# A change to a kernel

A Trainium2 kernel in raw Bass. Each change is traced through the code before it is run; then its result is given, and at the end why.

## The inputs

From the reference program:

~~~python
D_MODEL = 2048
BATCH = 1
SEQ = 512
DEPTH = 1
DEC_BATCH = 8
DEC_SEQ = 4
PAST_LEN = 4096
PAGE_SIZE = 128
MIX_A = D_MODEL // 2
MIX_B = D_MODEL - MIX_A
GDN_HEADS = 8
GDN_DK = MIX_A // GDN_HEADS
GDN_DV = MIX_A // GDN_HEADS
QK_W = GDN_HEADS * GDN_DK
QKV_W = 2 * QK_W + GDN_HEADS * GDN_DV
CONV_W = 4
CHUNK = 64
POOL_WINDOWS = (2, 4, 8, 16)
POOL_GROUPS = len(POOL_WINDOWS)
POOL_CH = MIX_B // POOL_GROUPS
POOL_BUF = max(POOL_WINDOWS) - 1
N_MEM = 256
X_HEADS = 4
X_HEAD_DIM = D_MODEL // X_HEADS
EPS = 1e-6
COL_ZA = QKV_W
COL_A = COL_ZA + GDN_HEADS * GDN_DV
COL_B = COL_A + GDN_HEADS
COL_U = COL_B + GDN_HEADS
COL_ZB = COL_U + MIX_B
IN_COLS = COL_ZB + MIX_B
kernel_name = "hymba_gdn_pool_memxattn_step"
_drawn_inputs = setup_inputs
def setup_inputs(seed: int = 0) -> dict:
    key = jax.random.key(seed)
    ks = jax.random.split(key, 26)
    f32 = jnp.float32
    n_l = DEPTH
    def nrm(k, shape, scale):
        return jax.random.normal(k, shape, f32) * scale
    def gain(k, shape):
        return 1.0 + 0.02 * jax.random.normal(k, shape, f32)
    dt = jnp.exp(jax.random.uniform(ks[11], (n_l, GDN_HEADS), f32, math.log(1e-3), math.log(1e-1)))
    dt_bias = dt + jnp.log(-jnp.expm1(-dt))
    a_log = jnp.log(jax.random.uniform(ks[12], (n_l, GDN_HEADS), f32, 1.0, 16.0))
    return {
        "x_prompt": nrm(ks[0], (BATCH, SEQ, D_MODEL), 1.0),
        "x_sample": nrm(ks[1], (DEC_BATCH, DEC_SEQ, D_MODEL), 1.0),
        "mem_prompt": nrm(ks[2], (BATCH, N_MEM, D_MODEL), 1.0),
        "cache_mem_k": nrm(ks[3], (n_l, DEC_BATCH, N_MEM, X_HEADS, X_HEAD_DIM), 1.0),
        "cache_mem_v": nrm(ks[4], (n_l, DEC_BATCH, N_MEM, X_HEADS, X_HEAD_DIM), 1.0),
        "state_delta": nrm(ks[5], (n_l, DEC_BATCH, GDN_HEADS, GDN_DK, GDN_DV), 0.1),
        "state_conv": nrm(ks[6], (n_l, DEC_BATCH, CONV_W - 1, QKV_W), 1.0),
        "state_pool": nrm(ks[7], (n_l, DEC_BATCH, POOL_BUF, MIX_B), 1.0),
        "norm_mix": gain(ks[8], (n_l, D_MODEL)),
        "w_in": nrm(ks[9], (n_l, D_MODEL, IN_COLS), D_MODEL ** -0.5),
        "conv_w": nrm(ks[10], (n_l, CONV_W, QKV_W), CONV_W ** -0.5),
        "a_log": a_log,
        "dt_bias": dt_bias,
        "gdn_norm": gain(ks[13], (n_l, GDN_DV)),
        "pool_w": nrm(ks[14], (n_l, POOL_GROUPS, POOL_CH, POOL_CH), POOL_CH ** -0.5),
        "pool_scale": gain(ks[15], (n_l, MIX_B)),
        "w_out": nrm(ks[16], (n_l, D_MODEL, D_MODEL), D_MODEL ** -0.5),
        "norm_mem": gain(ks[17], (n_l, D_MODEL)),
        "norm_cross": gain(ks[18], (n_l, D_MODEL)),
        "w_cq": nrm(ks[19], (n_l, D_MODEL, D_MODEL), D_MODEL ** -0.5),
        "w_ck": nrm(ks[20], (n_l, D_MODEL, D_MODEL), D_MODEL ** -0.5),
        "w_cv": nrm(ks[21], (n_l, D_MODEL, D_MODEL), D_MODEL ** -0.5),
        "w_co": nrm(ks[22], (n_l, D_MODEL, D_MODEL), D_MODEL ** -0.5),
        "norm_final": gain(ks[23], (D_MODEL,)),
    }
def setup_inputs(seed=0):
    import zlib
    import numpy as np
    out = dict(_drawn_inputs(seed))
    spreads = {}
    factors = {'gdn_norm': 7.543,
     'pool_scale': 8.0,
     'norm_mem': 2.824,
     'norm_cross': 8.0,
     'norm_final': 2.868}
    for name, (base, spread) in spreads.items():
        noise = np.random.default_rng([zlib.crc32(name.encode()), seed]).standard_normal(out[name].shape)
        drawn = base * np.exp(spread * noise) if base else spread * noise
        out[name] = jnp.asarray(drawn.astype(out[name].dtype))
    for name, factor in factors.items():
        out[name] = (out[name] * factor).astype(out[name].dtype)
    return out
~~~

## The kernel

This version passes the check below. Parts that the changes do not touch are left out, as marked.

~~~python
from contextlib import ExitStack
import numpy as np
import concourse.bass as bass
from concourse import mybir
F32 = mybir.dt.float32
F32R = mybir.dt.float32r
ALU = mybir.AluOpType
ACT = mybir.ActivationFunctionType
AX_X = mybir.AxisListType.X
P = 128
D = 2048
KT = D // P
# ... lines 13 to 15 left out
TOK = SEQ + NS
HALF = TOK // 2
HEADS = 8
# ... lines 19 to 28 left out
NG = 4
BUF = 15
EPS = 1e-6
# ... lines 32 to 37 stand in the diff
USEG = BUF + NT
# ... lines 39 to 46 stand in the diff
C_INV = C_BM + NB
C_EPS = C_INV + NG * 16
C_LNQ = C_EPS + 1
NCONST = C_EPS + 2
C_REQ = NCONST
NCONST_ALL = C_REQ + NB * NS
G_MIX, G_MEM, G_CROSS, G_FINAL, G_GDN, G_POOL = 0, 16, 32, 48, 64, 65
NGAIN = 73
NCONV = 4 * NQKV
# ... lines 56 to 68 stand in the diff
    j, i = j[:NS], i[:, :NS]
    c[:NS, C_SINCL:C_SINCL + NS] = (i // NT == j // NT) & (i >= j)
    c[:NS, C_SSUB:C_SSUB + NS] = -1.0 * ((i // NT == j // NT) & (i > j))
    c[:NS, C_BM:C_BM + NB] = j // NT == np.arange(NB)[None, :]
    for g, w in enumerate(WINDOWS):
        c[:, C_INV + 16 * g:C_INV + 16 * g + 16] = 1.0 / np.minimum(w, np.arange(16) + 1)
    c[:, C_EPS] = EPS
    c[:, C_LNQ] = -0.5 * np.log(P)
    c[:, C_REQ:] = (np.arange(NS)[None, :] // NT == np.arange(NB)[:, None]).reshape(1, NB * NS)
    return c
class Reused:
    def __init__(self, sem, left_at):
# ... lines 81 to 86 stand in the diff
        def sem(name):
            return ctx.enter_context(nc.semaphore(name))
        def put(name, shape, dtype, at):
            return nc.alloc_sbuf_tensor_at(name, [P] + list(shape), dtype, offset=ARENA + 4 * at)
        def area(start, end):
            pos = [start]
            def take(name, shape, dtype=F32):
                n = int(np.prod(shape))
                o = put(name, shape, dtype, pos[0])
                pos[0] += -(-n // 8) * 8
                assert pos[0] <= end, (name, pos[0], end)
                return o
# ... lines 99 to 115 left out
        cst = keep("cst", [NCONST])
# ... lines 117 to 120 left out
        M_W = keep.pos[0]
        M_HIMIX = M_END - KT * TOK
        M_DELTA = M_W + 3400
        M_ROWS = M_END - 576
        ident = cst[:, C_ID:C_ID + P]
# ... lines 126 to 128 left out
        dk = ctx.enter_context(nc.psum_tensor("dk", [P, 4, 512], F32))
# ... lines 130 to 133 left out
        def at_least(eng, s, v):
            if not (isinstance(v, int) and v <= 0):
                if isinstance(s, Reused):
                    eng.wait_ge(s.sem, s.at(v))
                else:
                    eng.wait_ge(s, v)
# ... lines 140 to 173 left out
        def cast_high(act, stage, j, q):
# ... lines 175 to 181 left out
            act.activation(hi[q % 2][:], w[q][:], ACT.Copy).then_inc(hi_cast, 1)
        def split_low(dve, stage, j, q):
# ... lines 184 to 189 left out
            dve.tensor_tensor(lo[q][:], w[q][:], hi[q % 2][:].bitcast(F32), ALU.subtract).then_inc(lo_split, 1)
        def multiply(pe, stage, j, q, xh, xl, n_tok=TOK, steps=None):
            w = 4 * (FIRST[stage] + j) + q
            steps = steps or {}
            pe.wait_ge(lo_split, w + 1)
            at_least(pe, pj_read, 4 * FIRST["head"] - 4 if is_first(j) and stage == "head" and q == 0 else w - 1)
            parts = [(0, HALF), (HALF, HALF)] if n_tok == TOK else [(0, n_tok)]
# ... lines 197 to 208 stand in the diff
            return pj[:, 2 * (q % 2):2 * (q % 2) + 2, 0:HALF] if n_tok == TOK else pj[:, 2 * (q % 2), 0:n_tok]
        def halves(x):
            return x.rearrange("p (b n) -> p b n", b=2)
        hm_hi = put("hm_hi", [KT, MEM], F32R, M_B)
        hm_lo = put("hm_lo", [KT, MEM], F32R, M_B + KT * MEM)
        vrow = put("vrow", [2, P], F32, M_A)
        scrow = put("scrow", [QKV], F32, M_W)
        sct = put("sct", [3, HEADS, NB, 3], F32, M_END - 3 * HEADS * NB * 3)
        take = area(M_W, M_END - 576)
# ... lines 218 to 236 left out
        def x_stats(act, n, src, rows):
# ... lines 238 to 241 left out
            xs, o = (xsm, 4) if n == 1 else (xst, 0)
# ... lines 243 to 251 left out
        def x_scale(dve, n, src, rows):
            xs, o = (xsm, 4) if isinstance(n, int) and n == 1 else (xst, 0)
# ... lines 254 to 256 left out
            dve.tensor_scalar(xs[0:rows, :], src[0:rows, :], stat[0:rows, o + 2:o + 3], None, ALU.mult).then_inc(x_scaled, 1)
# ... lines 258 to 264 left out
        def x_take_high(act, c, slot, part, dst, lo, rows, g0):
            act.wait_ge(x_turned, c + 1)
            for m in range(4):
                k = 4 * part + m
                a = act.activation(dst[:, k, bass.ds(lo, rows)], dk[:, slot % 3, m * rows:(m + 1) * rows], ACT.Copy,
                                   scale=gain[:, g0 + k:g0 + k + 1])
# ... lines 271 to 342 left out
        def pe_mem(pe):
# ... lines 344 to 348 left out
                def step(pe):
                    if c < 2:
                        pe.wait_ge(x_scaled, c + 1)
                    x_turn(pe, (xst, xsm)[c % 2], c, c, c // 2, P)
                return step
            def turn(j, b):
                def step(pe):
                    if b == 0:
                        pe.wait_ge(x_loaded, 16 * (j + 1))
                    if b == 4:
                        pe.wait_ge(x_scaled, j + 2)
                    x_turn(pe, xin[0] if b < 4 else xst, 8 * j + b, b + 2, b % 4, x_block(j))
                return step
            def turn_keys(g, i):
                def step(pe):
                    pe.wait_ge(pj_read, 4 * g + 4)
                    at_least(pe, kts_ready, 2 * g + i)
                    for d in range(2):
                        for m in range(2):
                            mm = pe.transpose(dk[:, 3, d * MEM + m * P:d * MEM + (m + 1) * P],
                                              mst[:, m, (2 * i + d) * P:(2 * i + d + 1) * P], ident)
                    mm.then_inc(m_turned, 1)
# ... lines 371 to 380 left out
            for j in range(MEM_GROUPS):
                for q in range(4):
                    steps = {}
                    if j == 0:
                        pe.wait_ge(x_bank, 2 * q + 2)
                        if q < 3:
                            steps = {2: [turn_mem(2 * q + 2)], 7: [turn_mem(2 * q + 3)]}
                    if 1 <= j <= 5:
                        steps = {3: [turn(j, 2 * q)], 9: [turn(j, 2 * q + 1)]}
# ... lines 390 to 473 left out
        ecol_ready = sem("ecol_ready")
        hw = low_area("hw", [4, 3])
        hc = low_area("hc", [4, 5])
        comp = low_area("comp", [CH + 1, BLK])
        xs = low_area("xs", [CH + 1, BLK])
        xt = low_area("xt", [CH + 1, BLK])
        take = area(M_DELTA, M_ROWS)
# ... lines 481 to 483 left out
        betab = take("betab", [TOK])
# ... lines 485 to 497 stand in the diff
        zs = take("zs", [TOK])
# ... lines 499 to 502 left out
        rs_s = take("rs_s", [P])
# ... lines 504 to 516 stand in the diff
            return x.unsqueeze(1).to_broadcast([P, CH, P])
        (row_ready, row_stored, row_loaded, s0_loaded, hw_ready, hc_ready, ext_state, ext_turned, st_ready, st_stored,
# ... lines 519 to 521 left out
        (qk_silu, vz_silu, sq_done, ssq_done, ln_done, rn_done, d_ready, d_exp, eg_ready, kq_normed, qg_ready,
         dmi_ready, db_ready, kk_done, at_ready, lt_ready, u_ready, kd_ready, v_turned, vb_ready) = (
            sem(n) for n in (
                "qk_silu", "vz_silu", "sq_done", "ssq_done", "ln_done", "rn_done", "d_ready", "d_exp", "eg_ready",
                "kq_normed", "qg_ready", "dmi_ready", "db_ready", "kk_done", "at_ready", "lt_ready",
                "u_ready", "kd_ready", "v_turned", "vb_ready"))
        tt_done, t_next = sem("tt_done"), sem("t_next")
        t0_done, t_ready, ltm_ready, p1_done, p1_ready, tu_done, u_next = (
# ... lines 530 to 535 stand in the diff
         rt_turned, rs_ready, vns_done, vns_ready, vx_ready, os_done, os_ready, s0_scaled, sup_done, s0_new,
# ... lines 537 to 546 left out
        take = area(M_W + 4096, M_W + 8192)
# ... lines 548 to 551 left out
        take = area(M_B, M_B + 10 * TOK)
# ... lines 553 to 591 left out
            def step(ins):
                na[0] += 1
                ins.then_inc(rowa, 1)
                act.wait_ge(rowa, ACT_ROWS_BEFORE[q] + na[0])
# ... lines 596 to 614 left out
            def step(ins):
                rd[0] += 1
                ins.then_inc(rowd, 1)
                dve.wait_ge(rowd, rd[0])
# ... lines 619 to 700 left out
            def step(pe):
                pe.wait_ge(ecol_ready, 3 * h + q + 1)
                pe.transpose(pj[0:3, 2 * (q % 2), 0:P], ext[:, SEQ:SEQ + 3], ident)
                pe.transpose(pj[0:24, 2 * (q % 2), P:2 * P], ecol[:].rearrange("p b j -> p (b j)"), ident).then_inc(ext_turned, 1)
            return step
        def act_st(act, h, q):
# ... lines 707 to 709 left out
            act.activation(st[0:24, q, 1, :], pj[0:24, 2 * (q % 2), P:2 * P], ACT.Copy).then_inc(st_ready, 1)
# ... lines 711 to 728 left out
        def act_delta(act, n, q, cast, rows, late_take=lambda: None):
# ... lines 730 to 732 left out
            if q == 0:
# ... lines 734 to 740 left out
                act.activation(SQ[:], kq[:, 0:2], ACT.Square).then_inc(sq_done, 1)
# ... lines 742 to 752 left out
                act.activation(rn[:, 0:TOK], rn[:, 0:TOK], ACT.Exp, scale=-0.5)
                act.activation(rn[:, TOK:2 * TOK], rn[:, TOK:2 * TOK], ACT.Exp, scale=-0.5,
                               bias=cst[:, C_LNQ:C_LNQ + 1]).then_inc(rn_done, 1)
                act.wait_ge(d_ready, n + 1)
                act.activation(dd[:, 0, 0:SEQ], dd[:, 0, 0:SEQ], ACT.Exp)
                act.activation(ds_[S_, :], ds_[S_, :], ACT.Exp).then_inc(d_exp, 1)
# ... lines 759 to 774 stand in the diff
                act.wait_ge(vx_ready, n + 1)
# ... lines 776 to 780 left out
                act.activation(halves(rno), dk[:, 0:2, 0:HALF], ACT.Ln, scale=1.0 / P, bias=eps_col).then_inc(oln_done, 1)
                act.wait_ge(oln_done, n + 1)
# ... lines 783 to 793 stand in the diff
        def start_columns(eng):
            eng.tensor_copy(xs[:], cst[:, C_E16:C_E16 + BLK].unsqueeze(1).to_broadcast([P, CH + 1, BLK])).then_inc(sub_step, 1)
        def dve_delta(dve, n, q, split, conv):
            if q == 0:
                split()
# ... lines 799 to 807 left out
                dve.tensor_scalar(ds_[S_, :], gcb[S_, SEQ:TOK], hc[S_, 0, 4:5], 0.0, ALU.subtract, ALU.min).then_inc(d_ready, 1)
# ... lines 809 to 814 left out
            if q == 1:
                kk = dk[:, 0:2, :].rearrange("p b (c n) -> p (b c) n", n=2 * P)
                dve.wait_ge(kk_done, n + 1)
                dve.wait_ge(db_ready, n + 1)
# ... lines 819 to 833 stand in the diff
                dve.tensor_tensor(kd, dk[:, 3, :].rearrange("p (c n) -> p c n", c=CH),
                                  hc[:, 2, 0:4].unsqueeze(2).to_broadcast([P, CH, P]), ALU.mult)
                dve.tensor_scalar(kds[S_, :], dk[S_, 2, P:2 * P], hc[S_, 2, 4:5], None, ALU.mult).then_inc(kd_ready, 1)
                start_columns(dve)
                split()
                dve.wait_ge(rep_done, n + 1)
# ... lines 840 to 842 left out
                dve.tensor_tensor(vb, dk[:, 3, :].rearrange("p (c n) -> p c n", c=CH),
# ... lines 844 to 859 stand in the diff
                        dve.wait_ge(ks_done, 3 * n + c)
                        dve.scalar_tensor_tensor(rr[:], dk[:, 0, 0:P], hc[:, 3, c:c + 1], vb[:, c, :], ALU.mult,
                                                 ALU.add).then_inc(r_ready, 1)
# ... lines 863 to 878 left out
                    else:
                        dve.scalar_tensor_tensor(sst[:, c % 2, :], sst[:, (c + 1) % 2, :], gcb[:, c * P + P - 1:c * P + P],
                                                 dk[:, 2, 0:P], ALU.mult, ALU.add).then_inc(s_ready, 1)
# ... lines 882 to 884 left out
                dve.tensor_tensor(os_, qs_, dk[:, 2, P:P + NS], ALU.add).then_inc(os_ready, 1)
                dve.wait_ge(sup_done, n + 1)
                dve.wait_ge(s0_scaled, n + 1)
                dve.tensor_tensor(s0[:].rearrange("p (r b) n -> p r (b n)", r=2), s0[:].rearrange("p (r b) n -> p r (b n)", r=2),
                                  dk[:, 0:2, :], ALU.add).then_inc(s0_new, 1)
# ... lines 890 to 892 left out
                dve.scalar_tensor_tensor(o[:, 0:SEQ], dk[:, 3, :], g, rno[:, 0:SEQ], ALU.mult, ALU.mult)
# ... lines 894 to 903 stand in the diff
            dve.tensor_tensor(tmp.rearrange("p (b t) -> p b t", b=NB), ks[:, :, 0, :], sample3(gcb[:]), ALU.mult)
            dve.tensor_copy(qs_.rearrange("p (b t) -> p b t", b=NB), ks[:, :, 1, :]).then_inc(rt_step, 1)
            dve.wait_ge(rt_step, 2 * n + 1)
            dve.tensor_tensor(tmp, vs[:, SEQ:TOK], tmp, ALU.subtract).then_inc(rt_step, 1)
            dve.wait_ge(rt_step, 2 * n + 2)
            dve.tensor_tensor(rt, tmp, betab[:, SEQ:TOK], ALU.mult).then_inc(rt_ready, 1)
        def pool_delta(pool, n, q, old, last=lambda: None):
            if q != 2:
                last()
            if q == 0:
# ... lines 914 to 918 left out
                pool.wait_ge(db_ready, n + 1)
# ... lines 920 to 935 stand in the diff
                pool.wait_ge(s0_loaded, 16 * n + 16)
                pool.tensor_tensor(s0[:], s0[:], sample3(gcb[:])[:, :, NT - 1:NT].to_broadcast([P, NB, P]),
                                   ALU.mult).then_inc(s0_scaled, 1)
                pool.wait_ge(vns_ready, n + 1)
                pool.tensor_tensor(vx[S_, :, :], vns[S_, :].unsqueeze(1).to_broadcast([NS, NB, P]),
                                   cst[S_, C_BM:C_BM + NB].unsqueeze(2).to_broadcast([NS, NB, P]), ALU.mult).then_inc(vx_ready, 1)
                pool.wait_ge(rno_ready, n + 1)
                pool.tensor_tensor(rno, rno, zs[:], ALU.mult).then_inc(rz_ready, 1)
        def pe_delta(n):
            chunk = lambda x, c: x[:, c * P:(c + 1) * P]
            def norms(pe):
# ... lines 947 to 952 left out
            def gram(pe):
# ... lines 954 to 960 left out
                for c in range(CH):
                    mm = pe.transpose(chunk(dk[:, 3], c), chunk(kq[:, 0], c), ident)
                mm.then_inc(kk_done, 1)
            def replicate(pe):
                pe.wait_ge(own_ready, n + 1)
                pe.wait_ge(at_ready, n + 1)
# ... lines 967 to 1009 stand in the diff
                    pe.matmul(dk[:, 0, 0:P], chunk(kq[:, 0], c), sst[:, (c + 1) % 2, :], start=True, stop=True).then_inc(ks_done, 1)
                return step
            def v_new(c):
                def step(pe):
                    if c == 0:
                        pe.wait_ge(u_next, NLEV * n + NLEV)
                        pe.wait_ge(vb_ready, n + 1)
                        pe.wait_ge(qg_ready, n + 1)
                        pe.wait_ge(at_ready, n + 1)
                    else:
                        pe.wait_ge(r_ready, 3 * n + c)
                    pe.matmul(dk[:, 1, 0:P], uu[:, c, :], vb[:, 0, :] if c == 0 else rr[:], start=True, stop=True).then_inc(vn_done, 1)
                return step
            def state_o(c):
                def step(pe):
                    pe.wait_ge(vn_ready, 4 * n + c + 1)
                    if c == 1:
                        pe.wait_ge(rt_step, 2 * n + 1)
                    if c == 2:
                        pe.wait_ge(rs_ready, n + 1)
                    pe.matmul(dk[:, 2, 0:P], kd[:, c, :], vn[:], start=True, stop=True)
                    if c > 0:
                        pe.matmul(chunk(dk[:, 3], c), sst[:, (c + 1) % 2, :], chunk(kq[:, 2], c), start=True, stop=False)
                    pe.matmul(chunk(dk[:, 3], c), vn[:], at_[:, c, :], start=(c == 0), stop=True).then_inc(so_done, 1)
# ... lines 1034 to 1041 left out
            def sample_turn(pe):
                pe.wait_ge(rt_ready, n + 1)
                pe.wait_ge(s_ready, 4 * n + 2)
                pe.transpose(dk[S_, 2, P:2 * P], rt, ident).then_inc(rt_turned, 1)
# ... lines 1046 to 1057 left out
            def o_norm(pe):
                pe.wait_ge(o_squared, n + 1)
                pe.wait_ge(s0_new, n + 1)
# ... lines 1061 to 1072 stand in the diff
        EXT_AT = {1: 8, 2: 12, 3: 4}
        def delta_steps(n):
            steps = [{}, {}, {}, {}]
            for (q, k), f in zip(PLACE, pe_delta(n)):
                steps[q].setdefault(k, []).append(f)
            return steps
        def sp_delta(sp, n, q):
            if q == 0:
# ... lines 1081 to 1083 left out
                for i, o in enumerate((gcb, betab)):
                    sp.dma_start(o[:], row_d[i, bass.ds(n, 1), :].to_broadcast([P, TOK])).then_inc(row_loaded, 16)
# ... lines 1086 to 1092 left out
        def loop_heads(eng, body, peel_last=False):
# ... lines 1094 to 1142 left out
        def dve_heads(dve):
            def body(h):
                for q in range(4):
                    def split():
                        split_low(dve, "head", h, q + 1)
                    def conv():
                        if q > 0:
                            dve_conv(dve, h, q - 1)
# ... lines 1151 to 1162 left out
        def pool_heads(pool):
            pool_rows(pool)
            def body(h):
                for q in range(4):
# ... lines 1167 to 1169 left out
                    if is_first(h):
# ... lines 1171 to 1176 stand in the diff
                    if is_first(h):
# ... lines 1178 to 1181 left out
        def pe_heads(pe):
            def body(h):
                steps = delta_steps(h - 1) if not is_first(h) else [{5: [pe_rows]}, {}, {}, {4: [pe_cols]}]
# ... lines 1185 to 1190 left out
        take = area(M_W, M_DELTA)
# ... lines 1192 to 1195 left out
        take = area(M_DELTA, M_HIMIX)
        pw = take("pw", [2, 2, P])
        take = area(M_ROWS, M_END)
# ... lines 1199 to 1365 left out
            def step(pe):
                pe.wait_ge(ucol_ready, 2 * g + i + 1)
                pe.transpose(pj[0:BUF, 2 * i, 0:P], ux[:, SEQ:SEQ + BUF], ident)
                pe.transpose(pj[0:NS, 2 * i, P:2 * P], ucol[:], ident).then_inc(ux_turned, 1)
            return step
        def pe_map(g):
            def step(pe):
                pe.wait_ge(d_tile, 2 * g + 2)
                pe.wait_ge(pw_loaded, 32 * g + 32)
                at_least(pe, ob_done, 2 * g)
                pe.wait_ge(oa_done, HEADS)
                for d in range(2):
                    for b in range(2):
                        for k in range(2):
                            mm = pe.matmul(dk[:, 2 * d + b, 0:HALF], pw[:, k, d, :], dpool[:, k, b * HALF:(b + 1) * HALF],
                                           start=(k == 0), stop=(k == 1))
                mm.then_inc(pooled, 1)
            return step
        def pe_pool(pe):
            def body(g):
                first = is_first(g)
                steps = delta_steps(HEADS - 1) if first else [{}, {}, {}, {}]
# ... lines 1388 to 1406 left out
        take = area(M_W, M_HIMIX)
# ... lines 1408 to 1443 left out
        def act_out(act):
            def body(j):
                for q in range(4):
# ... lines 1447 to 1452 left out
                    act.activation(a_hi[:, bass.ds(i, 1), :].rearrange("p o n -> p (o n)"), x2[q % 2][:], ACT.Copy,
                                   scale=gain[:, bass.ds(G_CROSS + i, 1)]).then_inc(h_high, 1)
# ... lines 1455 to 1498 left out
        def pe_out(pe):
            def split(m):
                return lambda pe: pe.wait_ge(mix_low, m)
            pe.wait_ge(ust_ready, 7)
            pe.wait_ge(mix_low, 2)
            for q in range(4):
                steps = {}
                if q == 0:
                    steps = {1: [pe_ux(NG - 1, 1)], 6: [pe_map(NG - 1)], 7: [split(3)], 13: [split(4)]}
# ... lines 1508 to 1613 left out
        take = area(M_W, M_END - 64 - 2 * NB * NS)
# ... lines 1615 to 1642 left out
        m4 = put("m4", [16], F32, M_END - 16)
# ... lines 1644 to 1657 stand in the diff
        exp_s = Reused(ln_done, HEADS)
        prt_ready = Reused(rn_done, HEADS)
        sv_high = Reused(d_exp, HEADS)
# ... lines 1661 to 1667 stand in the diff
        mx_done = Reused(at_ready, HEADS)
        nmax = Reused(u_ready, HEADS)
        prb_ready = Reused(kd_ready, HEADS)
        ptb_v = Reused(vb_ready, HEADS)
        cx_low = Reused(r_ready, 3 * HEADS)
# ... lines 1673 to 1675 left out
        def sp_attention(sp):
# ... lines 1677 to 1696 left out
            sp.wait_ge(sv_done.sem, sv_done.at(2))
# ... lines 1698 to 1702 left out
            sp.wait_ge(sv_done.sem, sv_done.at(5))
            load(values, 7, VALUES_AT)
            sp.wait_ge(sv_done.sem, sv_done.at(6))
# ... lines 1706 to 1837 left out
        def act_attention(act):
# ... lines 1839 to 1843 left out
            def exps(h):
                act.wait_ge(nmax.sem, nmax.at(h + 1))
                at_least(act, p_turned, h)
                for i in range(4):
                    a = act.activation(prb[:, i, :], scp(h)[:, i // 2, (i % 2) * 256:(i % 2) * 256 + 256], ACT.Exp,
                                       scale=col2[:, i:i + 1], bias=m4[:, 4 + i:5 + i], accum_out=m4[:, 8 + i:9 + i])
# ... lines 1850 to 1920 left out
        take = area(M_W + 6 * TOK + 64, M_END - 64)
# ... lines 1922 to 1953 left out
        def act_co(act):
            def body(j):
                for q in range(4):
# ... lines 1957 to 1959 left out
                    act.activation(xg[:, bass.ds(i, 1), :].rearrange("p o n -> p (o n)"), x2[q % 2][:], ACT.Copy,
                                   scale=gain[:, bass.ds(G_FINAL + i, 1)]).then_inc(xg_ready, 1)
# ... lines 1962 to 1971 left out
            for n in range(5):
                rows = P if n < 4 else NS
                for c in (0, 2):
                    act.wait_ge(y_turned.sem, y_turned.at(4 * n + c + 1))
                    at_least(act, y_stored[n % 2], 16 * (n // 2))
                    act.activation(yb[n % 2][0:rows, c * 512:(c + 1) * 512], pj[0:rows, c, :], ACT.Copy,
                                   scale=rs3[0:rows, n:n + 1]).then_inc(y_act, 1)
# ... lines 1979 to 2090 left out
~~~

## The check

Each version is built for the chip and then run in the instruction-level simulator with its race detector on. The run must end, and the outputs must be finite and agree with the reference within bounds. A version can fail by a data race, a semaphore race, a deadlock, NaN or inf, wrong values, a read of memory that it has not written, or a refusal by the build. The simulator fills memory that was never written with NaN and refuses most reads of bytes that still belong to an earlier tile.

## Change 1, to the kernel above

~~~diff
--- before.py
+++ after.py
@@ -32,6 +32,10 @@
 CH = SEQ // P
 LEVELS = 7
 BLK, L0 = 16, 4
+strip_rows = lambda r: min(4, BLK - 1 - 4 * r)
+strip_width = lambda r: BLK - 1 - 4 * r
+strip_size = lambda r: 5 * strip_rows(r) * strip_width(r)
+OWN_BANK = strip_size(0) + strip_size(2)
 CSEG = 3 + NT
 EXTN = 3 + SEQ + NB * CSEG
 YN = EXTN - 3
@@ -39,8 +43,9 @@
 UN = BUF + SEQ + NB * USEG
 NTILE = 128
 KW = 4
-C_ID, C_ONE, C_INCL, C_LEV = 0, 128, 256, 384
-C_SUB = C_LEV + (LEVELS - L0) * P
+C_ID, C_ONE, C_INCL, C_OWN, C_UP = 0, 128, 256, 384, 416
+T32 = 32
+C_SUB = C_UP + T32
 C_BLK, C_E16 = C_SUB + P, C_SUB + 2 * P
 C_SINCL = C_E16 + BLK
 C_SSUB, C_BM = C_SINCL + 32, C_SINCL + 64
@@ -56,13 +61,12 @@
 def constants():
     c = np.zeros((P, NCONST_ALL), np.float32)
     j, i = np.arange(P)[:, None], np.arange(P)[None, :]
-    def level(s, j, i):
-        return (i // (2 * s) == j // (2 * s)) & ((i // s) % 2 == 1) & ((j // s) % 2 == 0)
     c[:, C_ID:C_ID + P] = np.eye(P)
     c[:, C_ONE:C_ONE + P] = 1
     c[:, C_INCL:C_INCL + P] = i >= j
-    for n in range(L0, LEVELS):
-        c[:, C_LEV + (n - L0) * P:C_LEV + (n - L0 + 1) * P] = level(1 << n, j, i)
+    x = np.arange(T32)[None, :]
+    c[:, C_OWN:C_OWN + T32] = j % T32 // BLK == x // BLK
+    c[:, C_UP:C_UP + T32] = (j % T32 < BLK) & (x >= BLK)
     c[:, C_SUB:C_SUB + P] = -1.0 * ((i // BLK == j // BLK) & (i > j))
     c[:, C_BLK:C_BLK + P] = i // BLK == j // BLK
     c[:, C_E16:C_E16 + BLK] = j % BLK == np.arange(BLK)[None, :]
@@ -81,6 +85,9 @@
         self.sem, self.left_at = sem, left_at
     def at(self, v):
         return v + self.left_at
+class Tiles:
+    def __init__(self, wait, run):
+        self.wait, self.run = wait, run
 def build(nc, t):
     with ExitStack() as ctx:
         ARENA, ARENA_END = 16512, 229344
@@ -197,12 +204,16 @@
             for k in range(KT):
                 for m, (wt, x) in enumerate(((high[q % 2], xh), (high[q % 2], xl), (low[q], xh))):
                     for b, (o, n) in enumerate(parts):
+                        if m == 2 and b == len(parts) - 1:
+                            for step in steps.get(k, ()):
+                                if isinstance(step, Tiles):
+                                    step.wait(pe)
                         mm = pe.matmul(pj[:, 2 * (q % 2) + b, 0:n], wt[:, k, :], x(k, o, n),
                                        start=(k == 0 and m == 0), stop=(k == KT - 1 and m == 2))
                 if k == KT - 1:
                     mm.then_inc(tile_done, 1)
                 for step in steps.get(k, ()):
-                    step(pe)
+                    (step.run if isinstance(step, Tiles) else step)(pe)
         def tokens(x):
             return lambda k, o, n: x[:, k, o:o + n]
         def product(q, n_tok=TOK):
@@ -485,13 +496,21 @@
         dd = take("dd", [2, TOK])
         at_ = take("at", [CH, P])
         lt = take("lt", [CH, P])
-        ltm = take("ltm", [CH, P])
-        x1 = take("x1", [3, CH, P])
-        own_row = put("own_row", [CH + 1, BLK, BLK], F32, take.pos[0] - 2 * CH * P)
-        take("rep_end", [BLK * (CH + 1) * BLK - 2 * CH * P])
+        lt4 = take("lt4", [CH, T32])
+        t64 = take("t64", [CH, 2 * T32])
+        u32 = take("u32", [CH, T32])
+        uu = take("uu", [CH, P])
+        fold = take("fold", [CH, P])
+        take("sq_end", [2 * TOK - CH * P])
+        t32 = put("t32", [CH, T32], F32, take.pos[0] - 2 * TOK)
+        s32 = put("s32", [CH, T32], F32, take.pos[0] - 2 * TOK + CH * T32)
+        s64 = put("s64", [CH, 2 * T32], F32, take.pos[0] - 2 * TOK + 2 * CH * T32)
+        fold_at = take.pos[0] - 2 * TOK
+        own_row = put("own_row", [2, OWN_BANK], F32, take.pos[0] - 2 * TOK)
+        assert 2 * OWN_BANK <= 2 * TOK
         vbk = take("vbk", [2 * TOK])
         smp = take("smp", [9, NS])
-        SQ = put("sq", [2, TOK], F32, M_DELTA + 8 * TOK + 3 * CH * P)
+        SQ = put("sq", [2, TOK], F32, fold_at)
         take = area(M_B + 10 * TOK, M_B + 16 * TOK)
         s0 = take("s0", [NB, P])
         zraw = take("zraw", [TOK])
@@ -504,13 +523,11 @@
         vns = take("vns", [P])
         mixo = put("mixo", [KT, TOK], F32, M_B)
         d_, db_ = dd[:, 0, 0:SEQ].rearrange("p (c n) -> p c n", c=CH), dd[:, 1, 0:SEQ].rearrange("p (c n) -> p c n", c=CH)
-        uu, tt_, p1 = x1[:, 0], x1[:, 1], x1[:, 2]
         rn = vbk[:, 0:2 * TOK]
         vb = vbk[:, 0:SEQ].rearrange("p (c n) -> p c n", c=CH)
         kd = vbk[:, SEQ:2 * SEQ].rearrange("p (c n) -> p c n", c=CH)
         ds_, dbs, lts, us, ats, rt, tmp, qs_, os_ = (smp[:, i, :] for i in range(9))
         incl = cst[:, C_INCL:C_INCL + P]
-        lev = lambda l: cst[:, C_LEV + (l - L0) * P:C_LEV + (l - L0 + 1) * P]
         by_block = lambda x: x.rearrange("p (a i) -> p a i", i=BLK)
         S_ = slice(0, NS)
         def per_chunk(x):
@@ -530,6 +547,7 @@
             sem(n) for n in ("t0_done", "t_ready", "ltm_ready", "p1_done", "p1_ready", "tu_done", "u_next"))
         masked, comp_ready, own_ready, rep_done, sub_step = (
             sem(n) for n in ("masked", "comp_ready", "own_ready", "rep_done", "sub_step"))
+        tiles_zero = sem("tiles_zero")
         NLEV = LEVELS - L0
         NSUB = 2 * (BLK - 1) + 1
         (ks_done, r_ready, vn_done, vn_ready, so_done, s_ready, s_stored, ksq_done, qs_ready, rt_step, rt_ready,
@@ -759,16 +777,38 @@
                 act.activation(gcb[:], gcb[:], ACT.Exp).then_inc(eg_ready, 1)
             if q == 1:
                 cast()
+                act.wait_ge(tiles_zero, 1)
+                act.wait_ge(lt_ready, n + 1)
+                at_least(act, p1_done, NLEV * n)
+                for r in range(4):
+                    at = slice(r * T32, (r + 1) * T32)
+                    a = act.activation(lt4[at, :, BLK:T32], lt[at, :, r * T32 + BLK:(r + 1) * T32], ACT.Copy,
+                                       scale=cst[at, C_UP + BLK:C_UP + BLK + 1])
+                a.then_inc(ltm_ready, 1)
                 rows()
             if q == 2:
                 cast()
-                act.wait_ge(t0_done, n + 1)
-                act.activation(tt_, dk[:, 0, :].rearrange("p (c n) -> p c n", c=CH), ACT.Copy).then_inc(t_ready, 1)
-                for l in range(L0, LEVELS):
-                    act.wait_ge(p1_done, NLEV * n + l - L0 + 1)
-                    act.activation(p1, dk[:, 0, :].rearrange("p (c n) -> p c n", c=CH), ACT.Copy).then_inc(p1_ready, 1)
-                    if l == L0:
-                        late_take()
+                tiles32 = lambda b, m: dk[:, b, 0:CH * m].rearrange("p (c n) -> p c n", c=CH)
+                act.wait_ge(p1_done, NLEV * n + 1)
+                act.activation(s32[:], tiles32(0, T32), ACT.Copy, scale=-1.0).then_inc(p1_ready, 1)
+                late_take()
+                act.wait_ge(p1_done, NLEV * n + 2)
+                act.activation(s32[:], tiles32(0, T32), ACT.Copy, scale=-1.0).then_inc(p1_ready, 1)
+                for r in range(4):
+                    at = slice(r * T32, (r + 1) * T32)
+                    act.activation(uu[at, :, at], u32[at, :, :], ACT.Copy)
+                for r in range(2):
+                    at = slice(r * T32, (r + 1) * T32)
+                    act.activation(t64[at, :, at], t32[at, :, :], ACT.Copy)
+                act.wait_ge(tt_done, n + 1)
+                act.activation(t64[T32:2 * T32, :, 0:T32], tiles32(2, T32)[T32:2 * T32], ACT.Copy).then_inc(t_ready, 1)
+                act.wait_ge(tu_done, NLEV * n + 2)
+                act.activation(uu[0:T32, :, T32:2 * T32], tiles32(1, T32)[0:T32], ACT.Copy)
+                act.activation(uu[2 * T32:3 * T32, :, 3 * T32:4 * T32], tiles32(1, T32)[2 * T32:3 * T32], ACT.Copy).then_inc(u_next, 1)
+                act.wait_ge(p1_done, NLEV * n + 3)
+                act.activation(s64[2 * T32:4 * T32, :, :], tiles32(0, 2 * T32)[2 * T32:4 * T32], ACT.Copy, scale=-1.0).then_inc(p1_ready, 1)
+                act.wait_ge(tu_done, NLEV * n + 3)
+                act.activation(uu[0:2 * T32, :, 2 * T32:4 * T32], tiles32(1, 2 * T32)[0:2 * T32], ACT.Copy).then_inc(u_next, 1)
                 rows()
             if q == 3:
                 act.wait_ge(so_done, 4 * n + 4)
@@ -783,11 +823,13 @@
                 act.activation(rno, rno, ACT.Exp, scale=-0.5).then_inc(rno_ready, 1)
                 act.preload_act_table(ACT.Silu)
         CONV_C = 3
-        rep = dk[:, 0:3, :].rearrange("p b (c j i) -> p (b c) j i", j=BLK, i=BLK)[:, 0:CH + 1]
+        def strip(x, r):
+            o, n = (0 if r < 2 else strip_size(r - 2)), strip_size(r)
+            return x[:, r % 2, o:o + n].rearrange("p (c j i) -> p c j i", c=CH + 1, j=strip_rows(r))
         def substitute(eng, n):
             for j in range(BLK - 1):
                 eng.wait_ge(sub_step, NSUB * n + 2 * j + 1)
-                eng.tensor_tensor(xt[:, :, j + 1:BLK], rep[:, :, j, j + 1:BLK],
+                eng.tensor_tensor(xt[:, :, j + 1:BLK], strip(dk, j // 4)[:, :, j % 4, j % 4:],
                                   xs[:, :, j:j + 1].to_broadcast([P, CH + 1, BLK - 1 - j]), ALU.mult).then_inc(sub_step, 1)
                 eng.wait_ge(sub_step, NSUB * n + 2 * j + 2)
                 eng.tensor_tensor(xs[:, :, j + 1:BLK], xs[:, :, j + 1:BLK], xt[:, :, j + 1:BLK], ALU.add).then_inc(sub_step, 1)
@@ -819,15 +861,18 @@
                 dve.tensor_tensor(lt[:], kk[:, :, 0:P], db_, ALU.mult)
                 dve.tensor_tensor(lts[S_, :], dk[S_, 2, 0:NS], dbs[S_, :], ALU.mult).then_inc(lt_ready, 1)
                 dve.wait_ge(lt_ready, n + 1)
-                dve.tensor_tensor(uu, lt[:], per_chunk(cst[:, C_SUB:C_SUB + P]), ALU.mult)
+                dve.tensor_tensor(fold[:], lt[:], per_chunk(cst[:, C_SUB:C_SUB + P]), ALU.mult)
                 dve.tensor_tensor(us[S_, :], lts[S_, :], cst[S_, C_SSUB:C_SSUB + NS], ALU.mult).then_inc(masked, 1)
                 dve.wait_ge(masked, n + 1)
-                dve.tensor_reduce(comp[:, 0:CH, :], uu.rearrange("p c (a i) -> p c i a", i=BLK), AX_X, ALU.add)
+                dve.tensor_reduce(comp[:, 0:CH, :], fold[:].rearrange("p c (a i) -> p c i a", i=BLK), AX_X, ALU.add)
                 dve.tensor_reduce(comp[S_, CH, :], us[S_, :].rearrange("p (a i) -> p i a", i=BLK), AX_X, ALU.add).then_inc(comp_ready, 1)
                 dve.wait_ge(comp_ready, n + 1)
-                dve.tensor_tensor(own_row[:], comp[:].unsqueeze(2).to_broadcast([P, CH + 1, BLK, BLK]),
-                                  cst[:, C_E16:C_E16 + BLK].unsqueeze(1).unsqueeze(3).to_broadcast([P, CH + 1, BLK, BLK]),
-                                  ALU.mult).then_inc(own_ready, 1)
+                for r in range(4):
+                    m, w = strip_rows(r), strip_width(r)
+                    a = dve.tensor_tensor(strip(own_row, r), comp[:, :, BLK - w:BLK].unsqueeze(2).to_broadcast([P, CH + 1, m, w]),
+                                          cst[:, C_E16 + 4 * r:C_E16 + 4 * r + m].unsqueeze(1).unsqueeze(3).to_broadcast(
+                                              [P, CH + 1, m, w]), ALU.mult)
+                a.then_inc(own_ready, 1)
                 dve.wait_ge(dmi_ready, n + 1)
                 dve.tensor_tensor(at_[:], kk[:, :, P:2 * P], d_, ALU.mult)
                 dve.tensor_tensor(ats[S_, :], dk[S_, 2, NS:2 * NS], ds_[S_, :], ALU.mult).then_inc(at_ready, 1)
@@ -844,16 +889,12 @@
                                   hc[:, 1, 0:4].unsqueeze(2).to_broadcast([P, CH, P]), ALU.mult).then_inc(vb_ready, 1)
                 conv()
             if q == 2:
-                for l in range(L0, LEVELS):
-                    if l < LEVELS - 1:
-                        dve.wait_ge(tt_done, (NLEV - 1) * n + l - L0 + 1)
-                        dve.tensor_tensor(tt_, tt_, dk[:, 1, :].rearrange("p (c n) -> p c n", c=CH), ALU.subtract).then_inc(t_next, 1)
-                    dve.wait_ge(tu_done, NLEV * n + l - L0 + 1)
-                    dve.tensor_tensor(uu, uu, dk[:, 2, :].rearrange("p (c n) -> p c n", c=CH), ALU.subtract).then_inc(u_next, 1)
-                    if l == L0:
-                        conv()
-                    if l == L0 + 1:
-                        split()
+                dve.wait_ge(tu_done, NLEV * n + 1)
+                dve.tensor_tensor(u32[:], u32[:], dk[:, 1, 0:CH * T32].rearrange("p (c n) -> p c n", c=CH), ALU.add).then_inc(u_next, 1)
+                dve.wait_ge(u_next, NLEV * n + 1)
+                dve.transpose(t32[:].rearrange("p c n -> p (c n)"), u32[:].rearrange("p c n -> p (c n)")).then_inc(t_next, 1)
+                conv()
+                split()
             if q == 3:
                 for c in range(CH):
                     if c > 0:
@@ -894,10 +935,13 @@
                 dve.scalar_tensor_tensor(o[:, SEQ:TOK], os_, g, rno[:, SEQ:TOK], ALU.mult, ALU.mult).then_inc(oa_done, 1)
         def spread(dve, n):
             dve.wait_ge(sub_step, NSUB * n + NSUB)
-            dve.tensor_tensor(uu.rearrange("p c (a i) -> p c a i", i=BLK), xs[:, 0:CH, :].unsqueeze(2).to_broadcast([P, CH, P // BLK, BLK]),
-                              by_block(cst[:, C_BLK:C_BLK + P]).unsqueeze(1).to_broadcast([P, CH, P // BLK, BLK]), ALU.mult)
+            dve.tensor_tensor(u32[:].rearrange("p c (a i) -> p c a i", i=BLK),
+                              xs[:, 0:CH, :].unsqueeze(2).to_broadcast([P, CH, T32 // BLK, BLK]),
+                              by_block(cst[:, C_OWN:C_OWN + T32]).unsqueeze(1).to_broadcast([P, CH, T32 // BLK, BLK]), ALU.mult)
             dve.tensor_tensor(by_block(us[S_, :]), xs[S_, CH, :].unsqueeze(1).to_broadcast([NS, NS // BLK, BLK]),
                               by_block(cst[S_, C_BLK:C_BLK + NS]), ALU.mult).then_inc(u_ready, 1)
+            dve.wait_ge(u_ready, n + 1)
+            dve.transpose(t32[:].rearrange("p c n -> p (c n)"), u32[:].rearrange("p c n -> p (c n)")).then_inc(t0_done, 1)
         def sample_r(dve, n):
             dve.wait_ge(ksq_done, n + 1)
             ks = dk[:, 2, 256:320].rearrange("p (b r t) -> p b r t", b=NB, r=2)
@@ -920,16 +964,9 @@
                 pool.tensor_tensor(d_, d_, per_chunk(incl), ALU.mult)
                 pool.tensor_tensor(ds_[S_, :], ds_[S_, :], cst[S_, C_SINCL:C_SINCL + NS], ALU.mult).then_inc(dmi_ready, 1)
             if q == 1:
-                pool.wait_ge(lt_ready, n + 1)
-                at_least(pool, p1_done, NLEV * n + 0)
-                pool.tensor_tensor(ltm[:], lt[:], per_chunk(lev(L0)), ALU.mult).then_inc(ltm_ready, 1)
                 old()
             if q == 2:
-                at_least(pool, p1_done, NLEV * n + 1)
-                pool.tensor_tensor(ltm[:], lt[:], per_chunk(lev(L0 + 1)), ALU.mult).then_inc(ltm_ready, 1)
                 last()
-                at_least(pool, p1_done, NLEV * n + 2)
-                pool.tensor_tensor(ltm[:], lt[:], per_chunk(lev(L0 + 2)), ALU.mult).then_inc(ltm_ready, 1)
                 old()
             if q == 3:
                 pool.wait_ge(ksq_done, n + 1)
@@ -967,43 +1004,64 @@
                 pe.wait_ge(kd_ready, n + 1)
                 blk = cst[:, C_BLK:C_BLK + P]
                 for b in range(2):
-                    pe.matmul(dk[:, b, :], blk, own_row[:, 2 * b:2 * b + 2].rearrange("p c j i -> p (c j i)"), start=True, stop=True)
-                pe.matmul(dk[:, 2, 0:BLK * BLK], blk, own_row[:, CH].rearrange("p j i -> p (j i)"), start=True, stop=True).then_inc(rep_done, 1)
+                    e = strip_size(b) + strip_size(b + 2)
+                    mm = pe.matmul(dk[:, b, 0:e], blk, own_row[:, b, 0:e], start=True, stop=True)
+                mm.then_inc(rep_done, 1)
             def turn_v(pe):
                 pe.wait_ge(kd_ready, n + 1)
                 pe.wait_ge(vz_silu, n + 1)
                 for c in range(CH):
                     mm = pe.transpose(chunk(dk[:, 3], c), chunk(vs, c), ident)
                 mm.then_inc(v_turned, 1)
-            def turn_u(pe):
-                pe.wait_ge(u_ready, n + 1)
+            tile32 = lambda x, r, c: x[r * T32:(r + 1) * T32, c, :]
+            out32 = lambda b, r, c: dk[r * T32:(r + 1) * T32, b, c * T32:(c + 1) * T32]
+            def level16_p_wait(pe):
+                pe.wait_ge(ltm_ready, n + 1)
+                pe.wait_ge(t0_done, n + 1)
+            def level16_p(pe):
                 for c in range(CH):
-                    mm = pe.transpose(chunk(dk[:, 0], c), uu[:, c, :], ident)
-                mm.then_inc(t0_done, 1)
-            def level_p(l):
-                def step(pe):
-                    pe.wait_ge(ltm_ready, NLEV * n + l - L0 + 1)
-                    if l == L0:
-                        pe.wait_ge(t_ready, n + 1)
-                    else:
-                        pe.wait_ge(t_next, (NLEV - 1) * n + l - L0)
-                    for c in range(CH):
-                        mm = pe.matmul(chunk(dk[:, 0], c), ltm[:, c, :], tt_[:, c, :], start=True, stop=True)
-                    mm.then_inc(p1_done, 1)
-                return step
-            def level_u(l):
-                def step(pe):
-                    pe.wait_ge(p1_ready, NLEV * n + l - L0 + 1)
-                    if l > L0:
-                        pe.wait_ge(u_next, NLEV * n + l - L0)
-                    if l < LEVELS - 1:
-                        for c in range(CH):
-                            mm = pe.matmul(chunk(dk[:, 1], c), uu[:, c, :], p1[:, c, :], start=True, stop=True)
-                        mm.then_inc(tt_done, 1)
-                    for c in range(CH):
-                        mm = pe.matmul(chunk(dk[:, 2], c), p1[:, c, :], uu[:, c, :], start=True, stop=True)
-                    mm.then_inc(tu_done, 1)
-                return step
+                    for r in range(4):
+                        mm = pe.matmul(out32(0, r, c), tile32(lt4, r, c), tile32(t32, r, c), start=True, stop=True)
+                mm.then_inc(p1_done, 1)
+            def level16_u_wait(pe):
+                pe.wait_ge(p1_ready, NLEV * n + 1)
+            def level16_u(pe):
+                for c in range(CH):
+                    for r in range(4):
+                        mm = pe.matmul(out32(1, r, c), tile32(s32, r, c), tile32(u32, r, c), start=True, stop=True)
+                mm.then_inc(tu_done, 1)
+            def level32_p_wait(pe):
+                pe.wait_ge(t_next, n + 1)
+            def level32_p(pe):
+                for c in range(CH):
+                    for r in (0, 2):
+                        mm = pe.matmul(out32(0, r + 1, c), lt[r * T32:(r + 1) * T32, c, (r + 1) * T32:(r + 2) * T32],
+                                       tile32(t32, r, c), start=True, stop=True)
+                mm.then_inc(p1_done, 1)
+            def level32_u_wait(pe):
+                pe.wait_ge(p1_ready, NLEV * n + 2)
+            def level32_u(pe):
+                for c in range(CH):
+                    mm = pe.matmul(out32(2, 1, c), tile32(u32, 1, c), tile32(s32, 1, c), start=True, stop=True)
+                mm.then_inc(tt_done, 1)
+                for c in range(CH):
+                    for r in (0, 2):
+                        mm = pe.matmul(out32(1, r, c), tile32(s32, r + 1, c), tile32(u32, r + 1, c), start=True, stop=True)
+                mm.then_inc(tu_done, 1)
+            top, bottom = slice(0, 2 * T32), slice(2 * T32, 4 * T32)
+            def level64_p_wait(pe):
+                pe.wait_ge(t_ready, n + 1)
+            def level64_p(pe):
+                for c in range(CH):
+                    mm = pe.matmul(dk[bottom, 0, c * 2 * T32:(c + 1) * 2 * T32], lt[top, c, bottom], t64[top, c, :], start=True, stop=True)
+                mm.then_inc(p1_done, 1)
+            def level64_u_wait(pe):
+                pe.wait_ge(p1_ready, NLEV * n + 3)
+                pe.wait_ge(u_next, NLEV * n + 2)
+            def level64_u(pe):
+                for c in range(CH):
+                    mm = pe.matmul(dk[top, 1, c * 2 * T32:(c + 1) * 2 * T32], s64[bottom, c, :], uu[bottom, c, bottom], start=True, stop=True)
+                mm.then_inc(tu_done, 1)
             def state_k(c):
                 def step(pe):
                     pe.wait_ge(s_ready, 4 * n + c)
@@ -1061,12 +1119,12 @@
                 for b in range(2):
                     mm = pe.matmul(dk[:, b, 0:HALF], ones, sqo[:, b * HALF:(b + 1) * HALF], start=True, stop=True)
                 mm.then_inc(osum_done, 1)
-            return [norms, gram, replicate, turn_u, turn_v] + [f(l) for l in range(L0, LEVELS) for f in (level_p, level_u)] + [
+            return [norms, gram, replicate, turn_v, Tiles(level16_p_wait, level16_p), Tiles(level16_u_wait, level16_u), Tiles(level32_p_wait, level32_p), Tiles(level32_u_wait, level32_u), Tiles(level64_p_wait, level64_p), Tiles(level64_u_wait, level64_u),
                 v_new(0), state_o(0), sample_ks, state_k(1), v_new(1), state_o(1), state_k(2), sample_turn, v_new(2),
                 state_o(2), state_k(3), v_new(3), sample_v, state_o(3), sample_o, sample_s, o_norm]
         PLACE = [
-            (0, 6), (1, 0), (1, 10), (2, 4), (1, 13),
-            (2, 6), (2, 8), (2, 9), (2, 11), (2, 12), (2, 14),
+            (0, 6), (1, 0), (1, 10), (1, 13),
+            (2, 5), (2, 7), (2, 9), (2, 11), (2, 13), (2, 15),
             (3, 0), (3, 1), (3, 2), (3, 2), (3, 4), (3, 5), (3, 6), (3, 6), (3, 7),
             (3, 8), (3, 9), (3, 10), (3, 10), (3, 11), (3, 12), (3, 12), (3, 15),
         ]
@@ -1171,6 +1229,9 @@
                         last()
                     if is_first(h) and q == 3:
                         pool.wait_ge(mst_stored, 128)
+                        pool.memset(uu[:], 0.0)
+                        pool.memset(t64[:], 0.0)
+                        pool.memset(lt4[:], 0.0).then_inc(tiles_zero, 1)
                     def old():
                         if q < 3:
                             pool_ext(pool, h, q)
@@ -1644,14 +1705,14 @@
         ktb_loaded = [sem(f"ktb_loaded{i}") for i in range(2)]
         vtb_loaded = [sem(f"vtb_loaded{i}") for i in range(2)]
         kc_turned = Reused(t0_done, HEADS)
-        sk_done = Reused(p1_done, NLEV * HEADS)
+        sk_done = Reused(p1_done, 3 * HEADS)
         svr_turned = Reused(kk_done, HEADS)
         prs_turned = Reused(v_turned, HEADS)
-        sv_done = Reused(tu_done, NLEV * HEADS)
+        sv_done = Reused(tu_done, 3 * HEADS)
         sc_done = Reused(ks_done, 3 * HEADS)
         p_turned = Reused(vn_done, 4 * HEADS)
         cx_done = Reused(so_done, 4 * HEADS)
-        kct_a = Reused(p1_ready, NLEV * HEADS)
+        kct_a = Reused(p1_ready, 3 * HEADS)
         svr_a = Reused(sq_done, HEADS)
         qm_ready = Reused(lt_ready, HEADS)
         pm_ready = Reused(masked, HEADS)
@@ -1661,7 +1722,7 @@
         exp_p = Reused(eg_ready, HEADS)
         ptb_a = Reused(oln_done, HEADS)
         cx_high = Reused(rno_ready, HEADS)
-        kct_v = Reused(u_next, NLEV * HEADS)
+        kct_v = Reused(u_next, 3 * HEADS)
         nmax_s = Reused(d_ready, HEADS)
         prs_ready = Reused(kq_normed, HEADS)
         ctx_low_s = Reused(qg_ready, HEADS)
~~~

### Trace

1. Hunks in order.
- Helpers: `strip_rows`, `strip_width`, `strip_size`, `OWN_BANK`.
- Constants: the `C_LEV` masks go, `C_OWN` and `C_UP` (32 columns each) come, and `C_SUB` moves to 448.
- `Tiles` splits a step into wait and run; `multiply` issues the wait before the last product of that k.
- SBUF: `lt4`, `t64`, `u32`, `uu`, `fold`, `t32`, `s32`, `s64`, a two-bank `own_row`, and a moved `SQ`.
- A new semaphore `tiles_zero`.
- ACT q1 builds `lt4`; ACT q2 evacuates banks 0, 1 and 2 and assembles `uu`.
- `substitute` and the `own_row` writes use strips.
- DVE q2 shrinks to an add and a transpose; `spread` writes `u32` and `t32`.
- Pool loses `ltm`.
- PE gets three levels of 32- or 64-wide products, with new `PLACE` entries.
- Pool memsets at head 0, q 3.
- `Reused` offsets become 3*HEADS.

2. Constants. `C_SUB` = 416+32 = 448, so the table shrinks by 320 words and `M_W` moves down with it. NLEV = LEVELS-L0 = 3, so `Reused(..., 3 * HEADS)` keeps the old values. Per head `p1_done` gets three increments (levels 16, 32, 64), `tu_done` three, `p1_ready` three and `u_next` three (one DVE, two ACT). These match. `tt_done`, `t_next` and `ltm_ready` now rise once per head, and the printed waits use n+1.

3. Strips. The sizes are 5·4·15=300, 5·4·11=220, 5·4·7=140 and 5·3·3=45. Bank 0 holds 440 and bank 1 holds 265 columns, both under 512. For j=0, `strip(dk,0)[:,:,0,0:]` starts at column i=1, width 15. For j=6, r=1 starts at i=5 and `j%4`=2 gives i=7=j+1, width 9. For j=14, r=3 starts at 13, offset 2 gives 14+1=15, width 1. All match `xt[:, :, j+1:BLK]`. `replicate` reads `own_row[:, b, 0:e]` with e=440 and 265, and the four DVE writes fill exactly those columns. Closed.

4. SBUF layout. TOK=544. The old `SQ` address, 8·TOK+3·512, puts `lt4` 5376 words above `M_DELTA` in the new order. Then `t64` is at 5504, `u32` 5760, `uu` 5888, `fold` 6400, `sq_end` to 7488. The base `take.pos[0] - 2 * TOK` is 6400, so `t32` is 6400–6528, `s32` to 6656, `s64` to 6912, `own_row` 6400–7280 and `SQ` 6400–7488. `vbk` ends at 8576, lower than before, so space is no question.

5. Does the overlay race? `fold` is read by the reduce, then `own_row` overwrites it after `dve.wait_ge(comp_ready, n + 1)`. `t32` overwrites `own_row` in `spread`, after the DVE's `rep_done` wait. `s32` is written after `p1_done`, later still. The next head's `SQ` is written by ACT, which has waited `tu_done` NLEV*n+3, past every PE read of `s64`. The next `fold` follows `kk_done`, after the norm products that read `SQ` in PE order. Closed.

6. Zero bytes. `uu` below its block diagonal, `t64[0:32, :, 32:64]` and `lt4` columns 0–15 are never written except by the Pool memsets. `tiles_zero` sits on the third memset; each Q7 core takes instructions in order, so its completion covers the first two. ACT waits `tiles_zero` in q1, and PE waits ACT. No printed later write touches those zeros. Are the memsets early, over live bytes? The row area `area(M_W + 4096, M_W + 8192)` ends 4792 words above `M_DELTA`, below 5376. `pool.wait_ge(mst_stored, 128)` covers the memory-stage store. The placements of other memory-stage tiles are in left-out lines, so some doubt remains.

7. Level 16. `lt4` keeps columns 16–31 for partitions with j%32<16 through the per-partition scale. `level16_p` gives P = lt4ᵀ·T in bank 0, ACT stores -P, and `level16_u` gives (-P)ᵀ·U in bank 1. The DVE adds it to `u32` and transposes. Per the Trainium skill on the Vector engine, its transpose works as independent 32×32 blocks, which is exactly Uᵀ per tile. In the first trip `t0_done` 1 and `ltm_ready` 1 are met before the first product.

8. Level 32. Lhs `lt[r]` at columns r+1 times `t32[r]` lands in quadrant r+1, r=0,2. ACT copies all of bank 0; quadrants 0 and 2 still hold level-16 data, so they are written. `level32_u` contracts tile r+1 into quadrant r of bank 1, giving `uu[0:32, :, 32:64]` and `uu[64:96, :, 96:128]`. Bank 2 quadrant 1 gives `t64[32:64, :, 0:32]`. Signs agree, since `s32` carries the minus.

9. Level 64. `lt[top, c, bottom]` has K=64, M=64 and output start 64; `s64` bottom times `uu[bottom, c, bottom]` returns to partitions 0–63. `uu[bottom]` needs its diagonal, block (2,3) and zero at (3,2). The diagonal copies precede the ACT increment that makes `u_next` 3n+2. `v_new(0)` waits 3n+3, after the last block.

10. Is `u_next` a semaphore race with two incrementers? The DVE increment, 3n+1, follows `tu_done` 3n+1. ACT's first needs `tu_done` 3n+2, hence `level32_p`, hence `t_next`, which the DVE raises after its own `u_next` wait. The next head's DVE increment needs `tu_done` 3n+4, after PE passed `v_new`. Ordered.

11. PSUM. ACT reads bank 0 while PE is held for `p1_ready`. ACT reads bank 2 while `level32_u` writes bank 1. ACT reads bank 1 beside `level64_p` in bank 0, and `level64_u` waits `u_next` 3n+2. Different row tiles share bank 0 in `level16_p`, though. The Trainium skill on PSUM reports a vendor warning per bank, while the measured collision is per bank and quadrant. Here `out32(0, r, c)` gives each row tile its own quadrant, and rewrites from other row tiles come after a semaphore. Each start=True product stands alone, so a cleared bit harms no sum. By the measured rule this is clean; by the stricter warning it is a risk.

12. Deadlock. In q 2 PE runs at k=5,7,9,11,13,15. k=5 needs `spread`; 7 needs ACT's `s32`; 9 needs the DVE transpose; 11 needs the second `s32`, after `late_take`; 13 needs `t_ready`; 15 needs `p1_ready` 3. Each producer waits on PE only for earlier steps. Moving the wait before the last product of k adds no reverse edge. ACT q1 waits `lt_ready`, which comes from `gram` at (1,0), whose multiply needs the split called in q 0. `conv()` and `split()` follow `t_next`. No cycle is visible.

13. Operands. Start partitions are multiples of 32, including 96, which the Trainium skill on TensorE allows. Output starts select column tiles. `lt` rewritten in head n+1 follows `kk_done`, after PE's last `level64_p` read, and ACT's `lt` read was waited for by PE. Closed.

14. Weighing: no certain fault appears. The riskiest new accesses are the row tiles sharing a bank, closed by the distinct quadrants in `out32`, and the memsets, closed as far as printed by `mst_stored`. The forecast is a pass, with a PSUM or memory race as the main alternative.

Verdict before the run: it passes the check (chance of passing: 70 in 100).

### Result

The version passed the check. It also gave the right result on a Trainium2 chip.

## Why change 1 passed

A near version failed with a data race:

~~~text
RaceCondition: Serialization hazard (Pool instruction with Q7 core 2 reading SBUF partitions 32-47 then Pool instruction with Q7 core 0 reading SBUF partitions 32-47): the earlier instruction is Pool instruction #24 and engine Pool is only synchronized with Pool instructions through #21 when the current instruction issues; two Q7 cores both reading, or both writing, the same 16 SBUF partitions at the same time can corrupt data and hang the Pool engine (seen on trn2 hardware). Make the Pool engine wait for the earlier instruction's completion before it issues the current one.
Earlier instruction:
[cut]
~~~

From that version to this one (the hunks that bear on the fault; 7 others are left out):

~~~diff
--- before.py
+++ after.py
@@ -541,4 +548,5 @@
         masked, comp_ready, own_ready, rep_done, sub_step = (
             sem(n) for n in ("masked", "comp_ready", "own_ready", "rep_done", "sub_step"))
+        tiles_zero = sem("tiles_zero")
         NLEV = LEVELS - L0
         NSUB = 2 * (BLK - 1) + 1
@@ -770,4 +778,12 @@
             if q == 1:
                 cast()
+                act.wait_ge(tiles_zero, 1)
+                act.wait_ge(lt_ready, n + 1)
+                at_least(act, p1_done, NLEV * n)
+                for r in range(4):
+                    at = slice(r * T32, (r + 1) * T32)
+                    a = act.activation(lt4[at, :, BLK:T32], lt[at, :, r * T32 + BLK:(r + 1) * T32], ACT.Copy,
+                                       scale=cst[at, C_UP + BLK:C_UP + BLK + 1])
+                a.then_inc(ltm_ready, 1)
                 rows()
             if q == 2:
@@ -949,11 +965,4 @@
                 pool.tensor_tensor(ds_[S_, :], ds_[S_, :], cst[S_, C_SINCL:C_SINCL + NS], ALU.mult).then_inc(dmi_ready, 1)
             if q == 1:
-                pool.wait_ge(lt_ready, n + 1)
-                at_least(pool, p1_done, NLEV * n + 0)
-                for r in range(4):
-                    at = slice(r * T32, (r + 1) * T32)
-                    a = pool.tensor_tensor(lt4[at, :, :], lt[at, :, at], cst[at, C_UP:C_UP + T32].unsqueeze(1).to_broadcast([T32, CH, T32]),
-                                           ALU.mult)
-                a.then_inc(ltm_ready, 1)
                 old()
             if q == 2:
@@ -1217,4 +1232,5 @@
                         pool.memset(uu[:], 0.0)
                         pool.memset(t64[:], 0.0)
+                        pool.memset(lt4[:], 0.0).then_inc(tiles_zero, 1)
                     def old():
                         if q < 3:
~~~

The riskiest place is who builds `lt4`. Each of the four 32-row tiles takes a different column block of `lt`, so one instruction per start partition (0, 32, 64, 96) is needed.

The near version did this on Pool: `pool.tensor_tensor(lt4[at, :, :], lt[at, :, at], ...)`. The message gives the rule. Q7 cores count from an operand's start partition, and two cores reading the same 16 partitions at once are a hazard seen on trn2. Core 0 on partitions 32-47 means an operand starting at 32, so the later instruction is likely the r=1 multiply. The earlier one, #24, used core 2 there, so it is likely wider and starts at 0. Its name is cut. Pool was synchronized only through #21.

Here ACT does the work: `act.activation(lt4[at, :, BLK:T32], ...)`, with the row mask as a per-partition scale. The Pool compute instructions in the printed lines start at partition 0, so core k keeps the same partitions. The old `ltm[:]` multiply was safe for the same reason.

ACT writes only columns 16-31. `pool.memset(lt4[:], 0.0).then_inc(tiles_zero, 1)` supplies the rest, and `act.wait_ge(tiles_zero, 1)` orders ACT behind it. PE follows through `ltm_ready`.

The trace in hindsight. Recounting gives the same figures: strips 300, 220, 140 and 45, banks 440 and 265, `uu` at 5888, `SQ` 6400 to 7488, three increments per head.

Steps 6 and 7 carry the real protection, ACT's `lt4` over Pool zeros. No step asked which Q7 core serves which partitions, so the danger that the near run shows was passed without being tested.

The run settles the memset doubt of step 6 for the checker. The right result on the chip agrees with step 11's reading of row tiles in separate quadrants of one bank. Step 12 rested partly on left-out lines, the call of `spread` and the body of `late_take`.

To carry over. When work moves to 32-partition tiles, check the start partition of each Pool operand against earlier Pool instructions not yet waited for; give the shifted starts to another engine, or check for a wait.
